# A change to a kernel

A Trainium2 kernel in raw Bass. Each change is traced through the code before it is run; then its result is given, and at the end why.

## The inputs

From the reference program:

~~~python
D_MODEL = 1024
BATCH = 1
SEQ = 256
DEPTH = 2
N_HEADS = 16
HEAD_DIM = D_MODEL // N_HEADS
ROPE_DIM = HEAD_DIM // 4
ROPE_THETA = 500000.0
ATTN_SCALE = HEAD_DIM ** -0.5
DILATED_PAIRS = ((128, 1), (512, 4), (2048, 16))
N_DIL = len(DILATED_PAIRS)
BAND_BLOCK = 128
MOBA_BLOCK = 256
MOBA_TOPK = 3
MOBA_QCHUNK = 128
D_FF = 2816
CONV_WIDTH = 3
RMS_EPS = 1e-6
N_LAYERS_A = (DEPTH + 1) // 2
N_LAYERS_B = DEPTH // 2
DEPTH_2 = 1
ATT_HEADS = 8
HEAD_DIM_2 = 64
D_ATT = ATT_HEADS * HEAD_DIM_2
Q_BLOCK = 128
ATT_SCALE = HEAD_DIM_2 ** -0.5
FORGET_BIAS_MEAN = 2.0
D_CONV = 256
CONV_WIDTH_2 = 31
POOL_WINDOWS = (2, 4, 8, 16)
N_POOL = len(POOL_WINDOWS)
POOL_GROUP = 64
D_POOL = N_POOL * POOL_GROUP
D_MIX = D_ATT + D_CONV + D_POOL
D_IN = 3 * D_ATT + ATT_HEADS + 2 * D_CONV + D_POOL
FFN_CONV_WIDTH = 3
EPS = 1e-6
NEG = -1e30
_drawn_inputs = setup_inputs
def setup_inputs(seed=0):
    out = dict(first_inputs(seed))
    for name, value in second_inputs(seed + 1).items():
        if name != "x":
            out[name + "_2"] = value
    return out
def setup_inputs(seed=0):
    import zlib
    import numpy as np
    out = dict(_drawn_inputs(seed))
    spreads = {}
    factors = {'b_q_norm': 3.173,
     'b_k_norm': 3.525,
     'ffn_conv_b': 4.743,
     'norm1_g_2': 5.416,
     'q_norm_g_2': 8.0,
     'k_norm_g_2': 8.0,
     'conv_dw_b_2': 6.513,
     'conv_ln_g_2': 33.474,
     'conv_ln_b_2': 34.803,
     'norm2_g_2': 5.31}
    for name, (base, spread) in spreads.items():
        noise = np.random.default_rng([zlib.crc32(name.encode()), seed]).standard_normal(out[name].shape)
        drawn = base * np.exp(spread * noise) if base else spread * noise
        out[name] = __import__('jax').numpy.asarray(drawn.astype(out[name].dtype))
    for name, factor in factors.items():
        out[name] = (out[name] * factor).astype(out[name].dtype)
    return out
~~~

## The kernel

This version passes the check below. Parts that the changes do not touch are left out, as marked.

~~~python
import itertools
import numpy as np
import concourse.bass as bass
from concourse import mybir
from concourse.alu_op_type import AluOpType as ALU
P = 128
D = 1024
TOK = 256
KT = D // P
HEADS_A = 16
HD = 64
NDIL = 3
DILATED_PAIRS = ((128, 1), (512, 4), (2048, 16))
ROPE_DIM = HD // 4
ROPE_THETA = 500000.0
PAIRS_AB = HEADS_A // 2
HEADS_C = 8
PAIRS_C = HEADS_C // 2
D_FF = 2816
FT = D_FF // P
# ... lines 21 to 26 left out
RING = 6
AHEAD = 3
AHEAD_HI = AHEAD + 1
CHUNK = KT * P
# ... lines 31 to 35 left out
B_FFN = B_OUT + KT
C_PRE = B_FFN + 3 * FT
N_PRE = 7
# ... lines 39 to 42 left out
PAR_NORM = 0
PAR_GAIN = PAR_NORM + 6 * KT
PAR_SWAP = PAR_GAIN + 2 * NDIL + 4
# ... lines 46 to 49 left out
PAR_LNB = PAR_LNG + 2
PAR_PSC = PAR_LNB + 2
# ... lines 52 to 54 left out
N_PAR = PAR_PW + 2 * 2 * P
CON_ID = 0
CON_ONES = CON_ID + P
CON_BLK = CON_ONES + P
CON_EPS = CON_BLK + P
CON_COS = CON_EPS + 2
CON_SIN = CON_COS + TOK
# ... lines 62 to 64 left out
N_CON = CON_INV + 2 * TOK
def shape_constants():
    con = np.zeros((P, N_CON), np.float32)
# ... lines 68 to 71 left out
    half = ROPE_DIM // 2
# ... lines 73 to 101 left out
def build(nc, x_d, stream_d, par_d, con_d, out_d):
# ... lines 103 to 109 left out
    def sem(name):
        return nc.alloc_semaphore(name)
    w_raw = [sb(f"w_raw{s}", [P, CHUNK]) for s in range(RING)]
    w_hi = [sb(f"w_hi{s}", [P, CHUNK], F32R) for s in range(RING)]
    w_lo = [sb(f"w_lo{s}", [P, CHUNK], F32R) for s in range(RING)]
    xT = sb("xT", [P, KT, TOK])
    xg_hi = sb("xg_hi", [P, KT, TOK], F32R)
    xg_lo = sb("xg_lo", [P, KT, TOK], F32R)
    mix_hi = sb("mix_hi", [P, KT, TOK], F32R)
    mix_lo = sb("mix_lo", [P, KT, TOK], F32R)
    par = sb("par", [P, N_PAR])
    con = sb("con", [P, N_CON])
    zero = sb("zero", [P, 512], BF16)
    ln_x = sb("ln_x", [P, TOK])
    rms_r = sb("rms_r", [P, TOK])
    rope_t = sb("rope_t", [P, 2 * NDIL, 2, TOK])
    rope_b = sb("rope_b", [P, 2, 2, TOK])
# ... lines 127 to 137 left out
    sqx = [sq_all, v_t] + qk_swap + qk_rope + [rope_1, rope_2]
    qk_n = [[[sb(f"qk_n{b}{g}{r}", [P, TOK]) for r in range(2)] for g in range(NDIL)] for b in range(2)]
    v_n = [[sb(f"v_n{b}{g}", [P, 2, P]) for g in range(NDIL)] for b in range(2)]
    prob = [sb(f"prob{h}", [P, 3 * NDIL * P]) for h in range(2)]
    prob_t = [sb(f"prob_t{h}", [P, NDIL, 3 * P]) for h in range(2)]
# ... lines 143 to 153 left out
    bias_k = rope_t[0:HEADS_C, 0:4].rearrange("p a b t -> p (a b t)")
    fg = [rope_t[0:HEADS_C, 4 + n // 2, n % 2, :] for n in range(4)] + [rope_b[0:HEADS_C, 0, n, :] for n in range(2)]
    cv_a = [qk_n[0][1][i] for i in range(2)]
    cv_b = [qk_n[0][2][i] for i in range(2)]
    cv_e = [qk_n[1][1][i] for i in range(2)]
# ... lines 159 to 164 left out
    ps = nc.alloc_psum_tensor("ps", [P, 8 * 512], F32)
    def bank(b, lo=0, n=TOK):
        return ps[:, b * 512 + lo:b * 512 + lo + n]
    SS = 3
    w_loaded = [sem(f"w_loaded{s}") for s in range(RING)]
    w_hi_done = sem("w_hi_done")
    w_lo_done = sem("w_lo_done")
    tiles = sem("tiles")
    x_in = sem("x_in")
    par_in = sem("par_in")
    con_in = sem("con_in")
    rope_in = sem("rope_in")
    rest_in = sem("rest_in")
    pl_zeroed = sem("pl_zeroed")
    zeroed = sem("zeroed")
    acc_done = sem("acc_done")
    x_new = sem("x_new")
    x_sq = sem("x_sq")
    x_hi = sem("x_hi")
    x_lo = sem("x_lo")
# ... lines 185 to 187 left out
    x_r = sem("x_r")
    tables = sem("tables")
    blk_in = sem("blk_in")
    stored = sem("stored")
    class Att:
        def __init__(self, n):
# ... lines 194 to 207 left out
            self.masked = sem(f"{n}_masked")
# ... lines 209 to 226 left out
    att = [Att("aA"), Att("aB"), Att("aC")]
# ... lines 228 to 235 left out
    ln_pe = sem("ln_pe")
    ln_dve = sem("ln_dve")
    ln_act = sem("ln_act")
    side_lo = sem("side_lo")
# ... lines 240 to 248 left out
    def split_hi(eng, c, per, i):
        c = c + AHEAD_HI
        if i is None and c >= N_CHUNKS:
            return
        s = c % RING
        eng.wait_ge(w_loaded[s], at(16 * (c // RING + 1), 16 * per // RING, i))
        past(eng, tiles, c - RING + 1, per, i)
        nc.scalar.activation(w_hi[s][:], w_raw[s][:], ACT.Copy).then_inc(w_hi_done, 1)
    def split_lo(eng, c, per, i):
        c = c + AHEAD
        if i is None and c >= N_CHUNKS:
            return
        s = c % RING
# ... lines 262 to 279 stand in the diff
    def resid_act(eng, e, m):
        if e == 0:
            eng.wait_ge(x_in, 16 * (1 + m // (KT // 2)))
            eng.wait_ge(par_in, 16)
        else:
# ... lines 285 to 291 stand in the diff
            eng.wait_ge(x_in, 16 * (1 + m // (KT // 2)))
        g = PAR_NORM + KT * e + m
# ... lines 294 to 299 stand in the diff
            else:
                eng.wait_ge(x_add, 6 * e + n)
            nc.gpsimd.tensor_tensor(sqx[to][:], sqx[to][:], sqx[other][:], ALU.add).then_inc(x_add, 1)
    def resid_pe(eng, e, h):
        eng.wait_ge(x_add, 6 * e + 3 * h + 3)
        if e == 0:
            eng.wait_ge(con_in, 16)
        nc.tensor.matmul(bank(SS), con[:, CON_ONES:CON_ONES + P], sqx[4 * h][:], start=(h == 0), stop=(h == 1)).then_inc(x_ss, 1)
    def resid_act_r(eng, e):
        eng.wait_ge(x_ss, 2 * (e + 1))
        eng.wait_ge(con_in, 16)
        nc.scalar.activation(ln_x[:], bank(SS), ACT.Ln, scale=1.0 / D, bias=con[:, CON_EPS:CON_EPS + 1]).then_inc(x_ln, 1)
        eng.wait_ge(x_ln, e + 1)
        nc.scalar.activation(rms_r[:], ln_x[:], ACT.Exp, scale=-0.5).then_inc(x_r, 1)
# ... lines 314 to 323 left out
    STAGES = [
        dict(c0=A_QKV, nd=NDIL, pairs=PAIRS_AB, events=EVENTS3, norm=0, rope=rope_t, gain=PAR_GAIN, mask=CON_MASKA),
        dict(c0=B_QKV, nd=1, pairs=PAIRS_AB, events=EVENTS1, norm=2, rope=rope_b, gain=PAR_GAIN + 2 * NDIL, mask=CON_MASK1),
        dict(c0=C_QKV, nd=1, pairs=PAIRS_C, events=EVENTS1, norm=4, rope=None, gain=PAR_GAIN + 2 * NDIL + 2, mask=CON_MASK1),
    ]
    def att_stage(eng, who, st, tile, event, after=None):
        S = STAGES[st]
        T, pairs = 3 * S["nd"], S["pairs"]
# ... lines 332 to 350 left out
        for w in range(reach + 2 * turns, pairs + reach):
            window(w, 0, None)
    def kind(S, n):
        T = 3 * S["nd"]
# ... lines 355 to 373 left out
        return (7 * 512 + b * TOK) if S["nd"] == 1 else (6 + b) * 512
    def aux_out(m, lo=0, n=TOK):
        return bank((m + 1) % 3, TOK + lo, n)
# ... lines 377 to 392 stand in the diff
            if S["rope"] is None:
                nc.tensor.matmul(aux_out(m), con[:, CON_BLK:CON_BLK + P], qk_rope[role][:],
                                 start=True, stop=True).then_inc(a.aux, 1)
# ... lines 396 to 399 left out
        else:
            for tt in range(2):
                last = nc.tensor.transpose(aux_out(m, tt * P, P), v_t[:, tt * P:(tt + 1) * P],
                                           con[:, CON_ID:CON_ID + P])
            last.then_inc(a.aux, 1)
    def pe_event(eng, st, what, pr, per, i):
        S, a = STAGES[st], att[st]
        nd, T, b = S["nd"], 3 * S["nd"], pr % 2
        if what[0] == "S":
            h = int(what[1])
            lo, hi = HD * h, HD * h + HD
# ... lines 411 to 415 left out
            for qt in range(2):
                for g in range(nd):
                    q, k = qk_n[b][g]
                    out = score_out(S, h, qt, g)
                    last = nc.tensor.matmul(out, q[lo:hi, qt * P:(qt + 1) * P], k[lo:hi, 0:(qt + 1) * P],
                                            start=True, stop=(st < 2))
                    if st == 2:
                        last = nc.tensor.matmul(out, con[0:HEADS_C, CON_ONES:CON_ONES + P],
                                                bias_k[:, ds(at((2 * pr + h) * TOK, 2 * per * TOK, i), (qt + 1) * P)],
                                                start=False, stop=True)
            last.then_inc(a.score, 1)
        elif what[0] == "T":
# ... lines 428 to 430 left out
            for g in range(nd):
                bk = pt_bank(S, h, g)
                for n, o in enumerate((g * P, w + g * 2 * P, w + g * 2 * P + P)):
                    last = nc.tensor.transpose(bank(bk, n * P, P), prob[h][:, o:o + P], con[:, CON_ID:CON_ID + P])
            last.then_inc(a.pt, 1)
        elif what == "PV":
# ... lines 437 to 440 left out
            for g in range(nd):
                for kt, q0 in ((0, 0), (1, P)):
                    for h in range(2):
                        lo, hi = HD * h, HD * h + HD
                        last = nc.tensor.matmul(ps[lo:hi, pv_out(S, b) + q0:pv_out(S, b) + TOK],
# ... lines 446 to 448 left out
                                                skip_group_check=True)
            last.then_inc(a.pv, 1)
    def act_tile(eng, st, n, per, i):
        S, a = STAGES[st], att[st]
        N = 3 * S["nd"] * S["pairs"]
# ... lines 454 to 467 left out
        if role < 2:
            e = CON_EPS + 1 - role
            nc.scalar.activation(qk_r[role][:], aux_out(m), ACT.Ln, scale=(1.0, 1.0 / HD)[role],
                                 bias=con[:, e:e + 1]).then_inc(a.auxr, 1)
# ... lines 472 to 476 left out
    def act_event(eng, st, what, pr, per, i):
        S, a = STAGES[st], att[st]
        nd, b = S["nd"], pr % 2
        if what[0] == "S":
            h = int(what[1])
            eng.wait_ge(a.masked, at(2 * pr + h + 1, 2 * per, i))
            for qt in range(2):
                o0, o1 = prob_cols(S, qt)
                last = nc.scalar.activation(prob[h][:, o0:o1], prob[h][:, o0:o1], ACT.Exp, bias=nmax[h][:, qt:qt + 1],
# ... lines 486 to 499 left out
    def dve_tile(eng, st, n, per, i):
        S, a = STAGES[st], att[st]
        N = 3 * S["nd"] * S["pairs"]
# ... lines 503 to 518 left out
            eng.wait_ge(tiles, at(S["c0"] + m + 1, per, i))
# ... lines 520 to 530 left out
    def dve_event(eng, st, what, pr, per, i):
        S, a = STAGES[st], att[st]
        b = pr % 2
        if what[0] == "S":
# ... lines 535 to 540 left out
            for qt in range(2):
                o0, o1 = prob_cols(S, qt)
                last = nc.vector.tensor_tensor_reduce(prob[h][:, o0:o1], score_all(S, h, qt), con[:, mo + o0:mo + o1],
# ... lines 544 to 547 left out
        elif what[0] == "N":
# ... lines 549 to 552 left out
            for qt in range(2):
                o0, o1 = prob_cols(S, qt)
                last = nc.vector.tensor_scalar(prob[h][:, o0:o1], prob[h][:, o0:o1], rsum[h][:, qt:qt + 1], None, ALU.mult)
            last.then_inc(a.pn, 1)
        elif what == "X":
            eng.wait_ge(a.ohi, at(pr + 1, per, i))
            nc.vector.tensor_tensor(mix_lo[:, ds(at(pr, per, i), 1), :], ps[:, pv_out(S, b):pv_out(S, b) + TOK].rearrange("p (o t) -> p o t", o=1),
                                    mix_hi[:, ds(at(pr, per, i), 1), :].bitcast(F32), ALU.subtract).then_inc(a.olo, 1)
    def pool_tile(eng, st, n, per, i):
        S, a = STAGES[st], att[st]
        N = 3 * S["nd"] * S["pairs"]
        m = n - 1
        if (i is None and not 0 <= m < N) or m % 3 == 2:
# ... lines 566 to 568 left out
        tab = S["rope"]
        eng.wait_ge(a.raw, at(m + 1, per, i))
        nc.gpsimd.tensor_tensor(sq_all[:], qk_raw[role][:], qk_raw[role][:], ALU.mult).then_inc(a.sqall, 1)
        nc.gpsimd.tensor_tensor(rope_1[:], qk_raw[role][:], tab[:, 2 * g + role, 0, :], ALU.mult).then_inc(a.rot1, 1)
        eng.wait_ge(a.sq, at(k, kp, i))
        eng.wait_ge(a.sqall, at(k, kp, i))
        nc.gpsimd.tensor_tensor(sq_lo[role][:], sq_all[:], qk_sq[role][:].bitcast(F32), ALU.subtract).then_inc(a.sqlo, 1)
        eng.wait_ge(a.swap, at(k, kp, i))
        nc.gpsimd.tensor_tensor(rope_2[:], qk_swap[role][:], tab[:, 2 * g + role, 1, :], ALU.mult).then_inc(a.rot2, 1)
# ... lines 578 to 582 left out
    def pool_event(eng, st, what, pr, per, i):
        return
    NEXT = RING
# ... lines 586 to 638 stand in the diff
                split_hi(eng, c0 + RING - AHEAD_HI + (0, 1, 2, 6).index(m), 0, None)
            resid_act(eng, e, m)
        for m in range(4, KT + AHEAD_HI - RING):
            split_hi(eng, c0 + RING - AHEAD_HI + m, 0, None)
    def out_dve(eng, c0, e):
        def add(m):
            resid_dve_add(eng, m, out_bank(m), c0 + (m + 3 if m < 3 else m))
        for m in range(NEXT):
            add(m)
            if m in (0, 2, 5):
                split_lo(eng, c0 + RING - AHEAD + (0, 2, 5).index(m), 0, None)
# ... lines 650 to 653 left out
        for m in range(3, KT + AHEAD - RING):
            split_lo(eng, c0 + RING - AHEAD + m, 0, None)
    FFN_C0 = (A_FFN, B_FFN, C_FFN)
    def acc(m):
        return bank(4 + m // 2, (m % 2) * TOK)
# ... lines 659 to 670 left out
    def ffn_pe(f):
        e = 2 * f + 1
        def step(eng, j, per, i):
            F, b, c, cp = ffn[f], j % 2, ffn_chunk(f, j), 3 * per
# ... lines 675 to 687 stand in the diff
                out_zero(eng, range(4, 8))
            if i is not None or j >= 2:
                s = c % RING
                eng.wait_ge(w_lo_done, at(c + 1, cp, i))
                eng.wait_ge(F.glo, at(j - 1, per, i))
                for m in range(KT):
                    wh, wl = w_hi[s][:, m * P:(m + 1) * P], w_lo[s][:, m * P:(m + 1) * P]
                    nc.tensor.matmul(acc(m), wh, g_hi[b][:], start=False, stop=False, skip_group_check=True)
                    nc.tensor.matmul(acc(m), wh, g_lo[b][:], start=False, stop=False, skip_group_check=True)
                    last = nc.tensor.matmul(acc(m), wl, g_hi[b][:], start=False, stop=True, skip_group_check=True)
                    if m == KT - 1:
                        last.then_inc(tiles, 1)
                    elif i is None and j == FT + 1:
                        last.then_inc(acc_done, 1)
        return step
    def par_col(f, j, per, i, k):
        return par[:, ds(at(PAR_FFN + 8 * (f * FT + j) + k, 8 * per, i), 1)]
    def ffn_act(f):
        def step(eng, j, per, i):
            F, c, cp = ffn[f], ffn_chunk(f, j), 3 * per
            n = 3 if 2 <= j < FT else 2 if j < 2 else 1
            split_hi(eng, c, cp, i)
# ... lines 710 to 714 left out
            if i is not None or 0 <= t < FT:
                if i is not None or t >= 2:
                    eng.wait_ge(tiles, at(ffn_chunk(f, t) + 3, cp, i))
                eng.wait_ge(F.gated, at(t + 1, per, i))
                nc.scalar.activation(g_hi[t % 2][:], gated[:], ACT.Copy).then_inc(F.ghi, 1)
            t = j - 1
            work = i is not None or 0 <= t < FT
            if work:
                for s in range(2):
                    eng.wait_ge(F.up, at(2 * t + 1 + s, 2 * per, i))
                    nc.scalar.activation(cv_s[t % 2][s][:], up_s[t % 2][s][:], ACT.Identity,
                                         scale=par_col(f, t, per, i, 4 * s + 2),
                                         bias=par_col(f, t, per, i, 4 * s + 3)).then_inc(F.tap0, 1)
# ... lines 728 to 733 left out
    def ffn_dve(f):
        def step(eng, j, per, i):
            F, c, cp = ffn[f], ffn_chunk(f, j), 3 * per
# ... lines 737 to 749 left out
            if i is not None or j >= 2:
                eng.wait_ge(F.ghi, at(j - 1, per, i))
                nc.vector.tensor_tensor(g_lo[j % 2][:], gated[:], g_hi[j % 2][:].bitcast(F32),
                                        ALU.subtract).then_inc(F.glo, 1)
            if work:
                for k in range(1, 3):
                    for s in range(2):
# ... lines 757 to 760 left out
                        nc.vector.scalar_tensor_tensor(cv_s[b][s][:, k:TOK], up_s[b][s][:, 0:TOK - k],
                                                       par_col(f, t, per, i, 4 * s + 2 - k), cv_s[b][s][:, k:TOK],
                                                       ALU.mult, ALU.add).then_inc(F.tap1 if k == 1 else F.conv, 1)
            if n > 2:
                split_lo(eng, c + 2, cp, i)
        return step
    def ffn_pool(f):
        def step(eng, j, per, i):
# ... lines 769 to 774 left out
            nc.gpsimd.tensor_tensor(gated[:], gate_s[:], cv_s[t % 2][1][:], ALU.mult).then_inc(F.gated, 1)
# ... lines 776 to 779 left out
    def ffn_end_dve(eng, f):
        for m in range(KT):
            if m < KT - 2:
                eng.wait_ge(acc_done, f * (KT - 1) + (m | 1) + 1)
            else:
                eng.wait_ge(tiles, FFN_C0[f] + 3 * FT)
            nc.vector.tensor_tensor(xT[:, m, :], acc(m), xT[:, m, :], ALU.add).then_inc(x_new, 1)
            if m >= 1 and f < 2:
                resid_dve_lo(eng, 2 * f + 2, m - 1)
        if f < 2:
            resid_dve_lo(eng, 2 * f + 2, KT - 1)
# ... lines 791 to 801 stand in the diff
            if n == 1:
                resid_act_r(eng, 4)
            if n == 2:
                eng.wait_ge(pre_out, 1)
                nc.scalar.activation(fg[1], fg[0], ACT.Identity, bias=par[0:HEADS_C, PAR_BF:PAR_BF + 1]).then_inc(pre_act, 1)
                eng.wait_ge(pre_dve, 1)
                nc.scalar.activation(fg[3], fg[2], ACT.Exp, scale=-1.0).then_inc(pre_act, 1)
                eng.wait_ge(pre_act, 2)
                nc.scalar.activation(fg[4], fg[3], ACT.Ln, bias=1.0).then_inc(pre_act, 1)
            if n in (4, 6):
# ... lines 812 to 815 left out
                nc.scalar.activation(cv_e[t][:], cv_b[t][:], ACT.Sigmoid).then_inc(pre_act, 1)
        nc.scalar.preload_act_table_set("natural_log_exp_and_others")
    def pre_dve_f(eng):
        def glu(t):
            eng.wait_ge(pre_act, 4 + t)
            eng.wait_ge(zeroed, 3)
            nc.vector.tensor_tensor(cv_h[t][:, PADC:PADC + TOK], cv_a[t][:], cv_e[t][:], ALU.mult).then_inc(pre_dve, 1)
        def out(n):
            if n == 0:
                eng.wait_ge(x_r, 5)
            if n == 5:
                eng.wait_ge(pl_zeroed, 6)
            eng.wait_ge(tiles, C_PRE + n + 1)
            src = bank(n % 3)[0:HEADS_C, :] if n == 0 else bank(n % 3)
            r = rms_r[0:HEADS_C, :] if n == 0 else rms_r[:]
            nc.vector.tensor_tensor(PRE_OUT[n], src, r, ALU.mult).then_inc(pre_out, 1)
        for n in range(N_PRE):
# ... lines 833 to 835 left out
            if n == 2:
                eng.wait_ge(pre_act, 1)
                nc.vector.scalar_tensor_tensor(fg[2], fg[1], -1.0, fg[1], ALU.mult, ALU.max).then_inc(pre_dve, 1)
            if n == 3:
# ... lines 840 to 845 left out
                for h in range(HEADS_C):
                    last = nc.vector.tensor_scalar(bias_k[:, h * TOK:(h + 1) * TOK], fg[2],
# ... lines 848 to 853 left out
    def pre_pool_f(eng):
# ... lines 855 to 858 left out
        for t in range(2):
            eng.wait_ge(pre_out, 6 + t)
            src, k = 0, 1
            steps = ((1, 0, P), (2, HD, P)) if t == 0 else ((1, 0, P), (2, 0, P), (4, 0, P), (8, HD, P))
            for s, p0, p1 in steps:
# ... lines 864 to 871 left out
                src = dst
# ... lines 873 to 877 left out
            nc.gpsimd.tensor_tensor(pl[t][3 - src][:, POOL_PAD:], s0, pl[t][0][:, POOL_PAD:], ALU.subtract).then_inc(pre_pool, 1)
# ... lines 879 to 886 left out
    part, prods = rope_1, qk_swap
    def conv_w(t, j):
        return par[:, PAR_DW + t * CONV_C + j:PAR_DW + t * CONV_C + j + 1]
    def conv_taps(eng, n):
        for q in range(TAPS_PER * n, min(TAPS_PER * (n + 1), len(DVE_TAPS) + 1)):
            if q == len(DVE_TAPS):
                eng.wait_ge(tap_pool, 2 * POOL_TAPS - 1)
                eng.wait_ge(tap, q)
                nc.vector.tensor_tensor(cv_acc[1][:], cv_acc[1][:], part[:], ALU.add).then_inc(tap, 1)
                continue
            t, j = DVE_TAPS[q]
            src = cv_h[t][:, j:j + TOK]
            if j == 0:
                if t == 0:
                    eng.wait_ge(pre_dve, 5)
                nc.vector.tensor_scalar(cv_acc[t][:], src, conv_w(t, j), par[:, PAR_DWB + t:PAR_DWB + t + 1],
                                        ALU.mult, ALU.add).then_inc(tap, 1)
            else:
                eng.wait_ge(tap, q)
                nc.vector.scalar_tensor_tensor(cv_acc[t][:], src, conv_w(t, j), cv_acc[t][:],
                                               ALU.mult, ALU.add).then_inc(tap, 1)
    def conv_pool(eng):
        eng.wait_ge(pre_dve, 5)
        for q in range(POOL_TAPS):
            j = CONV_C - POOL_TAPS + q
            to = part if q == 0 else prods[q % 2]
            nc.gpsimd.tensor_scalar(to[:], cv_h[1][:, j:j + TOK], conv_w(1, j), None, ALU.mult).then_inc(tap_pool, 1)
            if q > 0:
                eng.wait_ge(tap_pool, 2 * q)
# ... lines 916 to 921 stand in the diff
                eng.wait_ge(tap, len(DVE_TAPS) + 1)
# ... lines 923 to 965 stand in the diff
                    eng.wait_ge(ln_dve, 3 + t)
                    nc.scalar.activation(cv_a[t][:], cv_b[t][:], ACT.Silu, scale=par[:, PAR_LNG + t:PAR_LNG + t + 1],
                                         bias=par[:, PAR_LNB + t:PAR_LNB + t + 1]).then_inc(ln_act, 1)
                nc.scalar.preload_act_table_set("natural_log_exp_and_others")
# ... lines 970 to 976 stand in the diff
            if k == 2:
                eng.wait_ge(ln_pe, 1)
# ... lines 979 to 996 stand in the diff
        @block.sync
        def _(sp):
            def load(s, c):
                sp.dma_start(w_raw[s][:], stream_d[ds(c, 1)].rearrange("o p n -> (o p) n")).then_inc(w_loaded[s], 16)
            half = KT // 2
            sp.dma_start(par[:, 0:PAR_FFN], par_d[:, 0:PAR_FFN]).then_inc(par_in, 16)
            sp.dma_start(xT[:, 0:half], x_d[0:half].rearrange("k p t -> p k t")).then_inc(x_in, 16)
            load(0, 0)
            sp.dma_start(con[:, 0:CON_COS], con_d[:, 0:CON_COS]).then_inc(con_in, 16)
            sp.dma_start(xT[:, half:KT], x_d[half:KT].rearrange("k p t -> p k t")).then_inc(x_in, 16)
            sp.dma_start(con[:, CON_COS:CON_MASKA], con_d[:, CON_COS:CON_MASKA]).then_inc(rope_in, 16)
            for s in range(1, AHEAD):
                load(s, s)
            sp.dma_start(con[:, CON_MASKA:], con_d[:, CON_MASKA:]).then_inc(rest_in, 16)
            load(AHEAD, AHEAD)
            sp.dma_start(par[:, PAR_FFN:], par_d[:, PAR_FFN:]).then_inc(rest_in, 16)
            for s in range(AHEAD + 1, RING):
                load(s, s)
            turns = N_CHUNKS // RING
            with sp.Fori(1, turns) as i:
                for s in range(RING):
                    sp.wait_ge(w_lo_done, i * RING + (s - RING + 1))
                    load(s, i * RING + s)
            for c in range(turns * RING, N_CHUNKS):
                sp.wait_ge(w_lo_done, c - RING + 1)
                load(c % RING, c)
            for m in range(KT):
                sp.wait_ge(x_new, 5 * KT + m + 1)
                sp.dma_start(out_d[m], xT[:, m, :]).then_inc(stored, 16)
            sp.wait_ge(stored, 16 * KT)
# ... lines 1027 to 1034 stand in the diff
                    pe.wait_ge(rest_in, 32)
                att_stage(pe, "pe", st, pe_tile, pe_event, side_pe(pe) if st == 2 else out_early(pe, st))
                out_pe(pe, st)
                ffn_stage(pe, st, ffn_pe(st))
        @block.scalar
        def _(act):
            nc.scalar.preload_act_table_set("natural_log_exp_and_others")
# ... lines 1042 to 1051 stand in the diff
                att_stage(act, "act", st, act_tile, act_event, side_act(act) if st == 2 else None)
                out_act(act, OUT_C0[st], 2 * st + 1)
                ffn_stage(act, st, ffn_act(st))
                if st < 2:
                    nc.scalar.preload_act_table_set("natural_log_exp_and_others")
                    ffn_end_act(act, 2 * st + 2)
        @block.vector
        def _(dve):
            dve.wait_ge(par_in, 16)
# ... lines 1061 to 1067 stand in the diff
                    pre_dve_f(dve)
                att_stage(dve, "dve", st, dve_tile, dve_event, side_dve(dve) if st == 2 else None)
                out_dve(dve, OUT_C0[st], 2 * st + 1)
                ffn_stage(dve, st, ffn_dve(st))
                ffn_end_dve(dve, st)
        @block.gpsimd
        def _(pool):
# ... lines 1075 to 1094 stand in the diff
                if st > 0:
                    resid_pool(pool, 2 * st)
                if st < 2:
# ... lines 1098 to 1103 left out
def weight_stream(w):
# ... lines 1105 to 1107 left out
    def qkv(m, nd, pairs, cols):
        for pr in range(pairs):
# ... lines 1110 to 1130 left out
    att = HEADS_C * HD
# ... lines 1132 to 1136 left out
        for half in range(2):
# ... lines 1138 to 1146 left out
def parameters(w):
    par = np.zeros((P, N_PAR), np.float32)
# ... lines 1149 to 1158 left out
    half = ROPE_DIM // 2
# ... lines 1160 to 1186 left out
def kernel(**inputs):
# ... lines 1188 to 1190 left out
    con = shape_constants()
# ... lines 1192 to 1204 left out
~~~

## The check

Each version is built for the chip and then run in the instruction-level simulator with its race detector on. The run must end, and the outputs must be finite and agree with the reference within bounds. A version can fail by a data race, a semaphore race, a deadlock, NaN or inf, wrong values, a read of memory that it has not written, or a refusal by the build. The simulator fills memory that was never written with NaN and refuses most reads of bytes that still belong to an earlier tile. The race detector takes semaphore waits and drains, with what follows from them, as order. Queue order serves between TensorE's matmuls and transposes, except in the row-tile case below; on another engine it does not order a compute instruction's write after an earlier compute instruction's read, whatever the distance. It also counts as data races, when nothing orders them, two engines on one PSUM bank and 32-partition quadrant, reads included; two matmuls from different row tiles of one tiling mode into one bank and quadrant; and two Pool instructions in which different Q7 cores both read or both write the same 16 partitions, the cores being counted from each operand's start partition. A wait on an engine's compute instruction covers its earlier compute instructions. Most reads of SBUF or PSUM bytes last written under another tensor's name are refused, padding included.

## Change 1, to the kernel above

~~~diff
--- before.py
+++ after.py
@@ -262,18 +262,34 @@
         eng.wait_ge(w_hi_done, at(c + 1, per, i))
         nc.vector.tensor_tensor(w_lo[s][:], w_raw[s][:], w_hi[s][:].bitcast(F32),
                                 ALU.subtract).then_inc(w_lo_done, 1)
-    def project(eng, c, per, i, out, hi, lo, split_of=None):
+    def project_k(eng, c, out, hi, lo, k):
         s = c % RING
+        wh, wl = w_hi[s][:, k * P:(k + 1) * P], w_lo[s][:, k * P:(k + 1) * P]
+        nc.tensor.matmul(out, wh, hi[:, k, :], start=(k == 0), stop=False)
+        nc.tensor.matmul(out, wh, lo[:, k, :], start=False, stop=False)
+        last = nc.tensor.matmul(out, wl, hi[:, k, :], start=False, stop=(k == KT - 1))
+        if k == KT - 1:
+            last.then_inc(tiles, 1)
+    def project(eng, c, per, i, out, hi, lo):
         eng.wait_ge(w_lo_done, at(c + 1, per, i))
         for k in range(KT):
-            if split_of is not None:
-                eng.wait_ge(x_lo, KT * split_of + k + 1)
-            wh, wl = w_hi[s][:, k * P:(k + 1) * P], w_lo[s][:, k * P:(k + 1) * P]
-            nc.tensor.matmul(out, wh, hi[:, k, :], start=(k == 0), stop=False)
-            nc.tensor.matmul(out, wh, lo[:, k, :], start=False, stop=False)
-            last = nc.tensor.matmul(out, wl, hi[:, k, :], start=False, stop=(k == KT - 1))
-            if k == KT - 1:
-                last.then_inc(tiles, 1)
+            project_k(eng, c, out, hi, lo, k)
+    def project_first(eng, c, out0, out1, e, lag):
+        for k in range(KT + lag):
+            if k < KT:
+                if k == 0:
+                    eng.wait_ge(w_lo_done, c + 1)
+                eng.wait_ge(x_lo, KT * e + k + 1)
+                project_k(eng, c, out0, xg_hi, xg_lo, k)
+            if k >= lag:
+                if k == lag:
+                    eng.wait_ge(w_lo_done, c + 2)
+                project_k(eng, c + 1, out1, xg_hi, xg_lo, k - lag)
+            if k == KT - 1 and e > 0:
+                resid_pe(eng, e, 0)
+        if e == 0:
+            resid_pe(eng, e, 0)
+        resid_pe(eng, e, 1)
     def resid_dve_add(eng, m, src, c):
         eng.wait_ge(tiles, c + 1)
         nc.vector.tensor_tensor(xT[:, m, :], src, xT[:, m, :], ALU.add).then_inc(x_new, 1)
@@ -285,7 +301,8 @@
             eng.wait_ge(x_new, KT * (e - 1) + m + 1)
         g = PAR_NORM + KT * e + m
         nc.scalar.activation(xg_hi[:, m, :], xT[:, m, :], ACT.Copy, scale=par[:, g:g + 1]).then_inc(x_hi, 1)
-        nc.scalar.activation(sqx[m][:], xT[:, m, :], ACT.Square).then_inc(x_sq, 1)
+        if e > 0:
+            nc.scalar.activation(sqx[m][:], xT[:, m, :], ACT.Square).then_inc(x_sq, 1)
     def resid_dve_lo(eng, e, m):
         eng.wait_ge(x_hi, KT * e + m + 1)
         if e == 0:
@@ -294,6 +311,10 @@
         nc.vector.scalar_tensor_tensor(xg_lo[:, m, :], xT[:, m, :], par[:, g:g + 1], xg_hi[:, m, :].bitcast(F32),
                                        ALU.mult, ALU.subtract).then_inc(x_lo, 1)
     def resid_pool(eng, e):
+        if e == 0:
+            for m in range(KT):
+                eng.wait_ge(x_in, 16 * (1 + m // (KT // 2)))
+                nc.gpsimd.tensor_tensor(sqx[m][:], xT[:, m, :], xT[:, m, :], ALU.mult).then_inc(x_sq, 1)
         for n, (to, other) in enumerate(((0, 1), (2, 3), (0, 2), (4, 5), (6, 7), (4, 6))):
             if n % 3 < 2:
                 eng.wait_ge(x_sq, KT * e + other + 1)
@@ -377,16 +398,19 @@
     def pe_tile(eng, st, n, per, i):
         S, a = STAGES[st], att[st]
         N = 3 * S["nd"] * S["pairs"]
-        if i is not None or n < N:
+        if i is None and st < 2 and n < 2:
+            if n == 0:
+                project_first(eng, S["c0"], bank(0), bank(1), S["norm"], 1 if st else 4)
+        elif i is not None or n < N:
             past(eng, a.raw, n - 2, per, i)
             past(eng, a.auxr, n - 3, per, i)
-            project(eng, S["c0"] + n, per, i, bank(n % 3), xg_hi, xg_lo, S["norm"] if n == 0 and i is None and st < 2 else None)
-            if i is None and st < 2 and n < 2:
-                resid_pe(eng, S["norm"], n)
+            project(eng, S["c0"] + n, per, i, bank(n % 3), xg_hi, xg_lo)
         m = n - 2
         if i is None and (m < 0 or m >= N):
             return
         role = m % 3
+        if st == 0 and m == 0 and i is None:
+            eng.wait_ge(blk_in, 1)
         eng.wait_ge(a.raw, at(m + 2 if i is not None else min(m + 2, N), per, i))
         if role < 2:
             eng.wait_ge(a.sq, at(qk_no(m) + 1, per * 2 // 3, i))
@@ -586,53 +610,52 @@
     def out_bank(m):
         return bank((m + 1) % 3, m // 3 * TOK) if m < NEXT else bank(SS + 1 + m - NEXT)
     OUT_C0 = (A_OUT, B_OUT, C_OUT)
+    FIVE, FOUR = range(5), (0, 3, 1, 4)
     OUT_EARLY = (
-        {0: ((0, 0, 6),), 1: ((1, 0, 6),), 2: ((2, 0, 6), (3, 0, 6)), 5: ((4, 0, 6),),
-         6: tuple((m, 6, 7) for m in range(5)) + ((5, 0, 4),), 9: ((5, 4, 6),)},
-        {0: ((0, 0, 5), (3, 0, 5)), 1: ((1, 0, 5),), 2: ((2, 0, 5), (4, 0, 5)), 3: tuple((m, 5, 6) for m in range(5)),
-         5: tuple((m, 6, 7) for m in range(5)), 6: ((5, 0, 4),)},
-        {},
+        {0: [(0, range(6))], 1: [(1, range(6))], 2: [(2, range(6)), (3, range(6))], 5: [(4, range(6))],
+         6: [(m, (6,)) for m in FIVE] + [(5, range(4))], 9: [(5, (4, 5))]},
+        {0: [(0, range(5)), (3, range(5))], 1: [(1, range(5))], 2: [(2, range(5)), (4, range(5))],
+         3: [(m, (5,)) for m in FIVE], 5: [(m, (6,)) for m in FIVE], 6: [(5, range(4))]},
+        {0: [(0, (0,)), (3, (0,))], 1: [(1, (0,)), (4, (0,))] + [(m, (1,)) for m in FOUR],
+         4: [(m, (6, 7)) for m in FOUR] + [(m, (2,)) for m in FOUR], 6: [(m, (4, 5)) for m in FOUR]},
     )
-    def out_part(eng, st, m, k0, k1):
+    def out_part(eng, st, m, ks, last):
         c = OUT_C0[st] + m
         s = c % RING
-        if k0 == 0:
-            eng.wait_ge(w_lo_done, c + 1)
-        if st < 2:
-            eng.wait_ge(att[st].olo, k1)
-        else:
-            eng.wait_ge(att[st].olo, PAIRS_C)
-            eng.wait_ge(side_lo, 4)
-        for k in range(k0, k1):
+        eng.wait_ge(w_lo_done, c + 1)
+        pairs = [k for k in ks if k < STAGES[st]["pairs"]]
+        if pairs:
+            eng.wait_ge(att[st].olo, max(pairs) + 1)
+        if len(pairs) < len(ks):
+            eng.wait_ge(side_lo, 4 if 4 in ks or 5 in ks else 2)
+        for k in ks:
             wh, wl = w_hi[s][:, k * P:(k + 1) * P], w_lo[s][:, k * P:(k + 1) * P]
+            end = last and k == ks[-1]
             nc.tensor.matmul(out_bank(m), wh, mix_hi[:, k, :], start=False, stop=False, skip_group_check=True)
             nc.tensor.matmul(out_bank(m), wh, mix_lo[:, k, :], start=False, stop=False, skip_group_check=True)
-            last = nc.tensor.matmul(out_bank(m), wl, mix_hi[:, k, :], start=False, stop=(k == KT - 1), skip_group_check=True)
-        if k1 == KT:
-            last.then_inc(tiles, 1)
+            mm = nc.tensor.matmul(out_bank(m), wl, mix_hi[:, k, :], start=False, stop=end, skip_group_check=True)
+        if last:
+            mm.then_inc(tiles, 1)
     def out_early(eng, st):
         def after(k):
-            if k < 3:
+            if k < (3 if st < 2 else 2):
                 eng.wait_ge(att[st].auxr, 3 * STAGES[st]["nd"] * STAGES[st]["pairs"] + k - 2)
                 out_zero(eng, ((k + 1) % 3,))
             for part in OUT_EARLY[st].get(k, ()):
-                out_part(eng, st, *part)
+                out_part(eng, st, *part, False)
         return after
     def out_zero(eng, banks):
         eng.wait_ge(zeroed, 1)
         for bk in banks:
             nc.tensor.matmul(bank(bk, 0, 512), zero[:, 0:P], zero[:, 0:512], start=True, stop=True, skip_group_check=True)
     def out_pe(eng, st):
-        done = {}
-        for parts in OUT_EARLY[st].values():
-            for m, k0, k1 in parts:
-                done[m] = k1
-        if not done:
+        done = [k for parts in OUT_EARLY[st].values() for m, ks in parts for k in [(m, k) for k in ks]]
+        if st == 2:
             eng.wait_ge(side_lo, 4)
-            out_zero(eng, range(3))
+            out_zero(eng, (0,))
         out_zero(eng, (SS + 1, SS + 2))
         for m in range(KT):
-            out_part(eng, st, m, done.get(m, 0), KT)
+            out_part(eng, st, m, [k for k in range(KT) if (m, k) not in done], True)
     def out_act(eng, c0, e):
         for m in range(KT):
             if m in (0, 1, 2, 6):
@@ -675,13 +698,14 @@
             if i is not None or j < FT:
                 if i is None and j == 0:
                     eng.wait_ge(x_new, KT * (e - 1) + NEXT)
-                if i is None and j == 1:
-                    eng.wait_ge(x_r, e + 1)
                 past(eng, F.up, 2 * (j - 1), 2 * per, i)
-                for s in range(2):
-                    project(eng, c + s, cp, i, bank(2 * s + b), xg_hi, xg_lo, e if j == s == 0 and i is None else None)
-                    if i is None and j == 0:
-                        resid_pe(eng, e, s)
+                if i is None and j == 0:
+                    project_first(eng, c, bank(0), bank(2), e, 2)
+                else:
+                    project(eng, c, cp, i, bank(b), xg_hi, xg_lo)
+                    if i is None and j == 1:
+                        eng.wait_ge(x_r, e + 1)
+                    project(eng, c + 1, cp, i, bank(2 + b), xg_hi, xg_lo)
                 c += 2
             if i is None and j == 1:
                 eng.wait_ge(x_new, KT * e)
@@ -791,11 +815,10 @@
     PRE_OUT = [fg[0], cv_a[0][:], cv_b[0][:], cv_a[1][:], cv_b[1][:],
                pl[0][0][:, POOL_PAD:POOL_PAD + TOK], pl[1][0][:, POOL_PAD:POOL_PAD + TOK]]
     def pre_pe(eng):
-        for n in range(N_PRE):
+        project_first(eng, C_PRE, bank(0), bank(1), 4, 1)
+        for n in range(2, N_PRE):
             past(eng, pre_out, n - 2, 0, None)
-            project(eng, C_PRE + n, 0, None, bank(n % 3), xg_hi, xg_lo, 4 if n == 0 else None)
-            if n < 2:
-                resid_pe(eng, 4, n)
+            project(eng, C_PRE + n, 0, None, bank(n % 3), xg_hi, xg_lo)
     def pre_act_f(eng):
         for n in range(N_PRE):
             split_hi(eng, C_PRE + n, 0, None)
@@ -916,6 +939,7 @@
                 nc.gpsimd.tensor_tensor(part[:], part[:], prods[q % 2][:], ALU.add).then_inc(tap_pool, 1)
     def side_pe(eng):
         ones = con[:, CON_ONES:CON_ONES + P]
+        early = out_early(eng, 2)
         def after(k):
             if k == 2:
                 eng.wait_ge(att[2].auxr, 3 * PAIRS_C)
@@ -923,43 +947,45 @@
                 for t in range(2):
                     last = nc.tensor.matmul(bank(0), ones, cv_acc[t][:], start=(t == 0), stop=(t == 1))
                 last.then_inc(ln_pe, 1)
+            elif k == 3:
+                eng.wait_ge(att[2].masked, HEADS_C)
+                eng.wait_ge(ln_act, 2)
+                for t in range(2):
+                    last = nc.tensor.matmul(bank(4), ones, cv_e[t][:], start=(t == 0), stop=(t == 1))
+                last.then_inc(ln_pe, 1)
                 eng.wait_ge(pre_pool, N_POOL_STEPS)
                 for t in range(2):
                     for g in range(2):
                         p0, p1 = HD * g, HD * g + HD
-                        last = nc.tensor.matmul(bank(1, t * TOK)[p0:p1, :],
+                        last = nc.tensor.matmul(bank(3, t * TOK)[p0:p1, :],
                                                 par[p0:p1, PAR_POOLW + t * HD:PAR_POOLW + (t + 1) * HD],
                                                 POOL_D[t][p0:p1, POOL_PAD:], start=True, stop=True)
-                last.then_inc(ln_pe, 1)
-            elif k == 3:
-                eng.wait_ge(ln_act, 4)
-                for t in range(2):
-                    last = nc.tensor.matmul(bank(2), ones, cv_e[t][:], start=(t == 0), stop=(t == 1))
                 last.then_inc(ln_pe, 1)
             elif k == 5:
                 eng.wait_ge(ln_act, 8)
                 for o in range(2):
                     for t in range(2):
                         w = PAR_PW + t * 2 * P + o * P
-                        last = nc.tensor.matmul(bank(2 * o, TOK), par[:, w:w + P], cv_a[t][:], start=(t == 0), stop=(t == 1))
+                        last = nc.tensor.matmul(bank(4 * o, TOK), par[:, w:w + P], cv_a[t][:], start=(t == 0), stop=(t == 1))
                 last.then_inc(ln_pe, 1)
+            early(k)
         return after
     def side_act(eng):
         def after(k):
             if k == 2:
-                eng.wait_ge(ln_pe, 2)
-                for t in range(2):
-                    nc.scalar.activation(mix_hi[:, 6 + t, :], bank(1, t * TOK), ACT.Copy,
-                                         scale=par[:, PAR_PSC + t:PAR_PSC + t + 1]).then_inc(ln_act, 1)
                 for t in range(2):
                     eng.wait_ge(ln_dve, t + 1)
                     nc.scalar.activation(cv_e[t][:], cv_b[t][:], ACT.Square).then_inc(ln_act, 1)
             elif k == 3:
+                eng.wait_ge(ln_pe, 2)
+                nc.scalar.activation(ln_x[:], bank(4), ACT.Ln, scale=1.0 / (2 * P),
+                                     bias=con[:, CON_EPS:CON_EPS + 1]).then_inc(ln_act, 1)
+                eng.wait_ge(ln_act, 3)
+                nc.scalar.activation(ln_x[:], ln_x[:], ACT.Exp, scale=-0.5).then_inc(ln_act, 1)
                 eng.wait_ge(ln_pe, 3)
-                nc.scalar.activation(ln_x[:], bank(2), ACT.Ln, scale=1.0 / (2 * P),
-                                     bias=con[:, CON_EPS:CON_EPS + 1]).then_inc(ln_act, 1)
-                eng.wait_ge(ln_act, 5)
-                nc.scalar.activation(ln_x[:], ln_x[:], ACT.Exp, scale=-0.5).then_inc(ln_act, 1)
+                for t in range(2):
+                    nc.scalar.activation(mix_hi[:, 6 + t, :], bank(3, t * TOK), ACT.Copy,
+                                         scale=par[:, PAR_PSC + t:PAR_PSC + t + 1]).then_inc(ln_act, 1)
             elif k == 4:
                 nc.scalar.preload_act_table_set("silu_and_others")
                 for t in range(2):
@@ -970,7 +996,7 @@
             elif k == 6:
                 eng.wait_ge(ln_pe, 4)
                 for o in range(2):
-                    nc.scalar.activation(mix_hi[:, 4 + o, :], bank(2 * o, TOK), ACT.Copy).then_inc(ln_act, 1)
+                    nc.scalar.activation(mix_hi[:, 4 + o, :], bank(4 * o, TOK), ACT.Copy).then_inc(ln_act, 1)
         return after
     def side_dve(eng):
         def after(k):
@@ -979,18 +1005,18 @@
                 for t in range(2):
                     nc.vector.scalar_tensor_tensor(cv_b[t][:], bank(0), -1.0 / (2 * P), cv_acc[t][:],
                                                    ALU.mult, ALU.add).then_inc(ln_dve, 1)
+            elif k == 3:
+                eng.wait_ge(ln_act, 4)
                 for t in range(2):
-                    eng.wait_ge(ln_act, 2)
-                    nc.vector.scalar_tensor_tensor(mix_lo[:, 6 + t, :], bank(1, t * TOK), par[:, PAR_PSC + t:PAR_PSC + t + 1],
-                                                   mix_hi[:, 6 + t, :].bitcast(F32), ALU.mult, ALU.subtract).then_inc(side_lo, 1)
-            elif k == 3:
+                    nc.vector.tensor_tensor(cv_b[t][:], cv_b[t][:], ln_x[:], ALU.mult).then_inc(ln_dve, 1)
                 eng.wait_ge(ln_act, 6)
                 for t in range(2):
-                    nc.vector.tensor_tensor(cv_b[t][:], cv_b[t][:], ln_x[:], ALU.mult).then_inc(ln_dve, 1)
+                    nc.vector.scalar_tensor_tensor(mix_lo[:, 6 + t, :], bank(3, t * TOK), par[:, PAR_PSC + t:PAR_PSC + t + 1],
+                                                   mix_hi[:, 6 + t, :].bitcast(F32), ALU.mult, ALU.subtract).then_inc(side_lo, 1)
             elif k == 6:
                 for o in range(2):
                     eng.wait_ge(ln_act, 9 + o)
-                    nc.vector.tensor_tensor(mix_lo[:, 4 + o, :], bank(2 * o, TOK), mix_hi[:, 4 + o, :].bitcast(F32),
+                    nc.vector.tensor_tensor(mix_lo[:, 4 + o, :], bank(4 * o, TOK), mix_hi[:, 4 + o, :].bitcast(F32),
                                             ALU.subtract).then_inc(side_lo, 1)
         return after
     with nc.Block() as block:
@@ -1027,8 +1053,6 @@
         @block.tensor
         def _(pe):
             for st in range(3):
-                if st == 0:
-                    pe.wait_ge(blk_in, 1)
                 if st == 2:
                     pre_pe(pe)
                     pe.wait_ge(pre_out, N_PRE)
@@ -1042,10 +1066,19 @@
             split_hi(act, -AHEAD_HI, 0, None)
             for m in range(KT):
                 resid_act(act, 0, m)
+                if m == 3:
+                    split_hi(act, 1 - AHEAD_HI, 0, None)
+            for c in range(2, AHEAD_HI):
+                split_hi(act, c - AHEAD_HI, 0, None)
             act.wait_ge(con_in, 16)
             nc.scalar.activation(blk[:], con[:, CON_BLK:CON_BLK + P], ACT.Copy).then_inc(blk_in, 1)
-            for c in range(1, AHEAD_HI):
-                split_hi(act, c - AHEAD_HI, 0, None)
+            act.wait_ge(rope_in, 16)
+            for tab, n0, n in ((rope_t, 0, 2 * NDIL), (rope_b, 2 * NDIL, 2)):
+                for k in range(n):
+                    for w, (src, col) in enumerate(((CON_COS, PAR_GAIN), (CON_SIN, PAR_SWAP))):
+                        c = col + n0 + k
+                        nc.scalar.activation(tab[:, k, w, :], con[:, src:src + TOK], ACT.Copy,
+                                             scale=par[:, c:c + 1]).then_inc(tables, 1)
             for st in range(3):
                 if st == 2:
                     pre_act_f(act)
@@ -1061,7 +1094,9 @@
             split_lo(dve, -AHEAD, 0, None)
             for m in range(KT):
                 resid_dve_lo(dve, 0, m)
-            for c in range(1, AHEAD):
+                if m == 3:
+                    split_lo(dve, 1 - AHEAD, 0, None)
+            for c in range(2, AHEAD):
                 split_lo(dve, c - AHEAD, 0, None)
             for st in range(3):
                 if st == 2:
@@ -1075,20 +1110,7 @@
             nc.gpsimd.memset(zero[:], 0.0).then_inc(zeroed, 1)
             nc.gpsimd.memset(cv_h[0][:], 0.0).then_inc(zeroed, 1)
             nc.gpsimd.memset(cv_h[1][:], 0.0).then_inc(zeroed, 1)
-            def tables_of(tab, k, n0):
-                for w, (src, col) in enumerate(((CON_COS, PAR_GAIN), (CON_SIN, PAR_SWAP))):
-                    c = col + n0 + k
-                    nc.gpsimd.tensor_scalar(tab[:, k, w, :], con[:, src:src + TOK], par[:, c:c + 1], None,
-                                            ALU.mult).then_inc(tables, 1)
-            pool.wait_ge(par_in, 16)
-            pool.wait_ge(rope_in, 16)
-            for k in range(2):
-                tables_of(rope_t, k, 0)
             resid_pool(pool, 0)
-            for k in range(2, 2 * NDIL):
-                tables_of(rope_t, k, 0)
-            for k in range(2):
-                tables_of(rope_b, k, 2 * NDIL)
             pool.wait_ge(tables, 4 * NDIL + 4)
             pool.wait_ge(zeroed, 3)
             for st in range(3):
~~~

### Trace

1. The hunks in order:
   - `project` is split into `project_k` and `project_first` (two chunks interleaved with a lag, `x_lo`, `w_lo_done`, `resid_pe` in bank 3).
   - The e=0 squares move from ScalarE to Pool (`sqx`, `x_sq`).
   - `pe_tile` takes `project_first` for n<2, and the `blk_in` wait moves to m=0.
   - `OUT_EARLY`, `out_part`, `out_early` and `out_pe` take k lists, and stage 2 now has early parts.
   - `ffn_pe` moves its `x_r` wait, and `pre_pe` uses `project_first`.
   - `side_pe`, `side_act` and `side_dve` swap banks 1 and 2 for 3 and 4 and renumber `ln_pe` and `ln_act`.
   - The prologues reorder splits, and the rope tables go from Pool to ScalarE.

2. Does `project_first` break accumulation groups? Outputs are bank 0 with bank 1, or 0 with 2 in the FFN, and `resid_pe` uses bank 3. Per the Trainium skill's PSUM page, a first matmul clears bits only in its own bank and quadrants, so interleaved groups in separate banks keep their sums. Chunk c ends at k=7 and chunk c+1 at k=7+lag, so `tiles` still rises in chunk order.

3. Can the wait for chunk c+1 block for ever? At the start (lag 4), PE waits `x_lo` 5 and then `w_lo_done` 2. VectorE does chunk 0, m=0..3, chunk 1, m=4; ScalarE does the same with `split_hi`. Chunk 1 needs only its load, which sync issues without a wait. In the FFN (lag 2), chunk OUT+9 comes from `range(3, 5)` on VectorE and from m==6 on ScalarE, whose `past` asks `tiles` >= OUT+4, already issued. The adds for m=6,7 need `tiles` OUT+7 and OUT+8, also earlier on PE. For `B_QKV` and `C_PRE`, splits run three chunks ahead during the FFN. No cycle.

4. Is bank 3 protected at FFN j=1? `project(... bank(b))` writes bank 1, freed by `x_new` >= KT*(e-1)+6. Then `x_r` >= e+1 stands before `bank(2 + b)`, which is bank 3. ScalarE's Ln has read bank 3 by then. At j=0, bank 2 falls under the same `x_new` wait. Closed.

5. The skipped `past(a.raw, n-2)` and `past(a.auxr, n-3)` for n=0,1 have arguments -2,-1 and -3,-2, so no passed value is lost. Reads of banks 0..3 by the earlier FFN precede `gated`, `F.glo` and the last FFN matmuls.

6. Pool squares: `x_sq` gets 8 increments from Pool at e=0 and 8 from ScalarE at each later e. Pool's adds wait 2, 4, 6, 8 with `other`+1. ScalarE's e=1 increments follow `x_new`, which follows `x_r`, `x_ss` and `x_add`, so they are ordered. Pool reads `xT` after `x_in` 16 or 32, the thresholds ScalarE uses. VectorE's later write to `xT` follows the same chain. Operands are SBUF, legal for Pool.

7. Tables on ScalarE: 6*2 + 2*2 = 16 increments, and Pool waits 4*3+4 = 16. `par_in` was waited in `resid_act(0)`, and `rope_in` is waited before COS and SIN are read. `Copy` with a pointer scale already serves `xg_hi`. `blk_in` precedes the first aux matmul, and `con_in` is waited by PE in `resid_pe`.

8. Stage 2, N=12. At k=0, `auxr` >= 10 covers aux m=9 in bank 1, and `raw` >= 12 was waited at m=10; bank 1 is zeroed. At k=1, `auxr` >= 11 covers m=10 in bank 2; bank 2 is zeroed. Parts m=0,3 lie in bank 1 and m=1,4 in bank 2. Aux m=11 and the mean use bank 0, so no later `start=True` touches banks 1 and 2.

9. Chunk lists: m in (0,3,1,4) gets k=0, 1, then 6,7 and 2, then 4,5, leaving [3]. m=2,5,6,7 get all eight. Each product appears once, and only the last call increments `tiles`. For (6,7) the wait is `side_lo` 2; for (4,5) it is 4.

10. Side counts:
    - `ln_pe`: 1 at k=2, then 2 and 3 at k=3, then 4 at k=5. ScalarE waits 2, 3, 4.
    - `ln_act`: squares 1,2; Ln 3; Exp 4; mix 5,6; silu 7,8; mix 9,10. Waits of 2, 3, 4, 6, 8 and 9+o all match.
    - `ln_dve`: 1,2 then 3,4. `side_lo`: 1,2 at k=3, then 3,4 at k=6.

11. Do two engines meet in one side bank? Bank 4's sum is read by Ln before `ln_act` 3. Bank 3 is read by ScalarE up to `ln_act` 6, and only then by VectorE. At k=6, ScalarE reads bank 0 then bank 4, while VectorE reads bank 0 after 9 and bank 4 after 10. PE writes bank 0 or 4 at k=5 after `ln_act` 8, and zeroes them after `side_lo` 4. Separate banks at each overlap.

12. Are banks 3 and 4 free at k=3? `masked` >= 8 says VectorE has read every score of the four pairs. `score_out` and `pt_bank` are among the omitted lines, so whether the last T events land in bank 3 or 4 cannot be shown. One head needs 128+256 = 384 columns, which fits one bank for scores and one for transposes; that is compatible with separate banks.

13. Can the new PE waits deadlock in the tail? k=1 asks `olo` >= 2, k=4 asks 3, k=3 asks `masked` 8. Stage 1, with the same `EVENTS1`, asks for the corresponding pairs at k=3 and k=5, so its passing does not cover the earlier slots. The new slots 1 and 4 are three apart, one period, which fits a PV in each. The slots of `EVENTS1` are left out. Chunk OUT+4 at k=1 is what `split_lo` with AHEAD 3 gives in that slot. The k=4 wait on `side_lo` 2 and the k=6 wait on 4 rest on PE work issued at k=3 and k=5.

14. WAR on `cv_b` and read after write on `ln_x`: VectorE's product follows `ln_act` 4, after both squares and Exp. PE reads `cv_e` after `ln_act` 2. The `POOL_D` reads keep their `pre_pool` wait.

15. No printed line yields a fault. The riskiest new access is PE's write of banks 3 and 4 at k=3, closed for score reads by `eng.wait_ge(att[2].masked, HEADS_C)`. What remains is a hang from the earlier `olo` and `masked` waits if the unseen event slots come later. The forecast is a pass.

Verdict before the run: it passes the check (chance of passing: 76 in 100).

### Result

The version failed with a semaphore race.

~~~text
SemaphoreRace: Pool (I-9342) waits for semaphore $109 x_in >= 16, which can be met by SP (I-53) (incremented it to 16) and also by SP (I-56) (incremented it to 32): on hardware the wait may pass after either.
~~~

## Trying a fix

The message says that Pool's wait `x_in >= 16` can pass on either of two SP transfers, I-53 or I-56. SP loads `xT[:, 0:half]` and `xT[:, half:KT]` on the one counter, and both are in flight. For m=0..3 the new `resid_pool` line `eng.wait_ge(x_in, 16 * (1 + m // (KT // 2)))` asks for 16 without ordering the second transfer after it. Partial increments from both halves can make 16 while bytes read for `sqx[m]` are missing. Moving the squares to Pool set this off. ScalarE reaches its own wait after `split_hi` has waited `w_loaded[0]`, a transfer issued after the first half; VectorE likely has similar cover. A repair must tie each wait to its own half. Separate counters do that, and keep Pool's early start, which waiting for 32 would lose. The waits of all three engines need the new names.

~~~diff
--- before.py
+++ after.py
@@ -171,5 +171,5 @@
     w_lo_done = sem("w_lo_done")
     tiles = sem("tiles")
-    x_in = sem("x_in")
+    x_in = [sem(f"x_in{h}") for h in range(2)]
     par_in = sem("par_in")
     con_in = sem("con_in")
@@ -296,5 +296,5 @@
     def resid_act(eng, e, m):
         if e == 0:
-            eng.wait_ge(x_in, 16 * (1 + m // (KT // 2)))
+            eng.wait_ge(x_in[m // (KT // 2)], 16)
             eng.wait_ge(par_in, 16)
         else:
@@ -307,5 +307,5 @@
         eng.wait_ge(x_hi, KT * e + m + 1)
         if e == 0:
-            eng.wait_ge(x_in, 16 * (1 + m // (KT // 2)))
+            eng.wait_ge(x_in[m // (KT // 2)], 16)
         g = PAR_NORM + KT * e + m
         nc.vector.scalar_tensor_tensor(xg_lo[:, m, :], xT[:, m, :], par[:, g:g + 1], xg_hi[:, m, :].bitcast(F32),
@@ -314,5 +314,5 @@
         if e == 0:
             for m in range(KT):
-                eng.wait_ge(x_in, 16 * (1 + m // (KT // 2)))
+                eng.wait_ge(x_in[m // (KT // 2)], 16)
                 nc.gpsimd.tensor_tensor(sqx[m][:], xT[:, m, :], xT[:, m, :], ALU.mult).then_inc(x_sq, 1)
         for n, (to, other) in enumerate(((0, 1), (2, 3), (0, 2), (4, 5), (6, 7), (4, 6))):
@@ -1027,8 +1027,8 @@
             half = KT // 2
             sp.dma_start(par[:, 0:PAR_FFN], par_d[:, 0:PAR_FFN]).then_inc(par_in, 16)
-            sp.dma_start(xT[:, 0:half], x_d[0:half].rearrange("k p t -> p k t")).then_inc(x_in, 16)
+            sp.dma_start(xT[:, 0:half], x_d[0:half].rearrange("k p t -> p k t")).then_inc(x_in[0], 16)
             load(0, 0)
             sp.dma_start(con[:, 0:CON_COS], con_d[:, 0:CON_COS]).then_inc(con_in, 16)
-            sp.dma_start(xT[:, half:KT], x_d[half:KT].rearrange("k p t -> p k t")).then_inc(x_in, 16)
+            sp.dma_start(xT[:, half:KT], x_d[half:KT].rearrange("k p t -> p k t")).then_inc(x_in[1], 16)
             sp.dma_start(con[:, CON_COS:CON_MASKA], con_d[:, CON_COS:CON_MASKA]).then_inc(rope_in, 16)
             for s in range(1, AHEAD):
~~~

Each half of `xT` now has one transfer and one counter, so a wait for 16 can be met only by the transfer whose bytes are read next, on Pool, ScalarE and VectorE alike. The patch takes one more semaphore, and a left-out use of `x_in` as a single object would stop the build. The earlier `olo` and `masked` waits of stage 2 rest on left-out event slots, and a hang or race there may have been hidden. A pass is more likely than not. Chance of passing: 74 in 100.

The patched version passed the check.

The pass confirms that one counter per half of `xT` ends the semaphore race, and that the hidden stage 2 waits the forecast feared do not fail the check; the patched version was not run on a chip. The patch cures the fault at the price of one more semaphore. "A repair must tie each wait to its own half" is too strong: waiting for 32 would also be unambiguous.

## Why change 1 failed

The rule comes from the Trainium skill's page "DMA: Bandwidth & Descriptors": with two DMAs in flight on one semaphore, early engine completions of the later one can fill the count before the earlier one has landed, so a threshold below their common total does not by itself prove that the earlier one has landed. A later increment is safe when it is ordered after the wait, or after the increments that the wait counted. Nothing gave Pool's wait either order.

Before the change Pool had no wait on `x_in`. ScalarE's came after `split_hi` had waited for `load(0, 0)`. By the same page a load over 128 partitions runs on all 16 DMA engines, as both of these do, and an increment lands only after every earlier write of its DMA engine, so that wait already covered the first half. VectorE's wait stands behind `x_hi`, which ScalarE raises after its own. For m=4..7 the threshold 32 needs both loads.

The chip is exposed too: Pool, which had no such cover, could read stale parts of `xT`. Chip behaviour here was not run.

The trace in hindsight. Step 6 went wrong: "Pool reads `xT` after `x_in` 16 or 32, the thresholds ScalarE uses." It took a threshold from existing waits as proof, and asked neither which load could raise the count to 16 nor what ScalarE had waited for beforehand. The printed `sync` block answers the first: two `dma_start` calls increment `x_in`, with only `load(0, 0)` and the `con` load between them and no wait. The prologue answers the second: `split_hi(act, -AHEAD_HI, 0, None)` stands before ScalarE's waits, and Pool has nothing like it.

Step 15 therefore had no ground for "No printed line yields a fault", and its riskiest access, the writes of banks 3 and 4, was not where the run failed; the patched version passed with those writes unchanged. Step 7 counted `tables` and checked `par_in` and `rope_in`, the last two raised by one DMA each, but the same question was never put to `x_in`.

To carry over. When a change adds a wait on a DMA semaphore, list every DMA that increments it and can be in flight then. A threshold below their common total does not prove that a particular load has landed, even if other engines already wait on that number: they may be covered by an earlier wait that the new engine lacks.
